# Short-convolution and RG-LRU hybrid block with head norms and projections

A Trainium2 kernel in Tile, and a series of changes to it. Each change is traced through the code, then its result is given.

The kernel normalises 2048 tokens in four chunks of 512, transposes or scales them into `xh` and `xl`, and forms each projection tile in `unit` as 24 matmuls over high and low parts. `pairs` walks convolution and LRU tiles, four chunks each; elementwise work is spread over the vector, scalar and GpSimd engines, and deferred closures place the gate and head-sum matmuls between later units. Squares of every head are summed through slices of `sel` into the single accumulator `norm_ps`, except for convolution tile 7, each chunk of which takes its own tile of `pss`. Gated outputs and head scales pass through DRAM tiles `yd` and `rsd`, and a second phase multiplies their product by `w_out`, adds `x` and normalises. Tags with fixed slot counts bound the buffers, and tracked tile accesses order the engines.

## The reference

~~~python
import math
import jax, jax.numpy as jnp
from jax import lax
import numpy as np
D_MODEL = 1024
BATCH = 1
SEQ = 2048
DEPTH = 1
EXPAND = 2
D_MIX = EXPAND * D_MODEL
D_CONV = D_MIX // 2
D_LRU = D_MIX - D_CONV
N_CONV_HEADS = 8
N_LRU_HEADS = 16
LRU_HEAD_DIM = D_LRU // N_LRU_HEADS
SHORT_CONV_WIDTH = 3
LRU_CONV_WIDTH = 4
RG_LRU_C = 8.0
RMS_EPS = 1e-6
IN_COLS = 4 * D_CONV + 2 * D_LRU
kernel_name = "hymba_shortconv_rglru_hybrid"
def rms_norm(x, g):
    xf = x.astype(jnp.float32)
    xf = xf * lax.rsqrt(jnp.mean(xf * xf, axis=-1, keepdims=True) + RMS_EPS)
    return xf.astype(x.dtype) * g
def headwise_rms_norm(y, n_heads, g):
    b, s, d = y.shape
    yh = y.reshape(b, s, n_heads, d // n_heads).astype(jnp.float32)
    yh = yh * lax.rsqrt(jnp.mean(yh * yh, axis=-1, keepdims=True) + RMS_EPS)
    return yh.reshape(b, s, d).astype(y.dtype) * g
def causal_depthwise_conv(u, w):
    k_width = w.shape[0]
    s = u.shape[1]
    up = jnp.pad(u, ((0, 0), (k_width - 1, 0), (0, 0)))
    out = up[:, 0:s, :] * w[0]
    for k in range(1, k_width):
        out = out + up[:, k:k + s, :] * w[k]
    return out
def short_conv_mixer(b_gate, c_gate, x_in, conv_w):
    return b_gate * causal_depthwise_conv(c_gate * x_in, conv_w)
def _lru_combine(left, right):
    a1, b1 = left
    a2, b2 = right
    return a1 * a2, a2 * b1 + b2
def rg_lru_mixer(x_in, conv_w, conv_b, w_a, b_a, w_i, b_i, lam):
    bsz, s, d = x_in.shape
    u = causal_depthwise_conv(x_in, conv_w) + conv_b
    uh = u.reshape(bsz, s, N_LRU_HEADS, LRU_HEAD_DIM)
    r = jax.nn.sigmoid(jnp.einsum('bshd,hde->bshe', uh, w_a).reshape(bsz, s, d) + b_a)
    i = jax.nn.sigmoid(jnp.einsum('bshd,hde->bshe', uh, w_i).reshape(bsz, s, d) + b_i)
    log_a = RG_LRU_C * r.astype(jnp.float32) * jax.nn.log_sigmoid(lam.astype(jnp.float32))
    a = jnp.exp(log_a)
    mult = jnp.sqrt(-jnp.expm1(2.0 * log_a))
    drive = mult * (i * u).astype(jnp.float32)
    _, h = lax.associative_scan(_lru_combine, (a, drive), axis=1)
    return h.astype(x_in.dtype)
def setup_inputs(seed: int = 0) -> dict:
    key = jax.random.key(seed)
    ks = jax.random.split(key, 16)
    f32 = jnp.float32
    x = jax.random.normal(ks[0], (BATCH, SEQ, D_MODEL), f32)
    ln_g = 1.0 + 0.02 * jax.random.normal(ks[1], (D_MODEL,), f32)
    w_in = jax.random.normal(ks[2], (D_MODEL, IN_COLS), f32) * D_MODEL ** -0.5
    conv_w = jax.random.normal(ks[3], (SHORT_CONV_WIDTH, D_CONV), f32) * SHORT_CONV_WIDTH ** -0.5
    lru_conv_w = jax.random.normal(ks[4], (LRU_CONV_WIDTH, D_LRU), f32) * LRU_CONV_WIDTH ** -0.5
    lru_conv_b = 0.02 * jax.random.normal(ks[5], (D_LRU,), f32)
    w_a = jax.random.normal(ks[6], (N_LRU_HEADS, LRU_HEAD_DIM, LRU_HEAD_DIM), f32) * LRU_HEAD_DIM ** -0.5
    b_a = 0.02 * jax.random.normal(ks[7], (D_LRU,), f32)
    w_i = jax.random.normal(ks[8], (N_LRU_HEADS, LRU_HEAD_DIM, LRU_HEAD_DIM), f32) * LRU_HEAD_DIM ** -0.5
    b_i = 0.02 * jax.random.normal(ks[9], (D_LRU,), f32)
    a_init = jax.random.uniform(ks[10], (D_LRU,), f32, minval=0.9, maxval=0.999)
    lam = jnp.log(a_init) - jnp.log1p(-a_init)
    conv_out_g = 1.0 + 0.02 * jax.random.normal(ks[11], (D_CONV,), f32)
    lru_out_g = 1.0 + 0.02 * jax.random.normal(ks[12], (D_LRU,), f32)
    w_out = jax.random.normal(ks[13], (D_MIX, D_MODEL), f32) * D_MIX ** -0.5
    final_g = 1.0 + 0.02 * jax.random.normal(ks[14], (D_MODEL,), f32)
    return {"x": x, "ln_g": ln_g, "w_in": w_in, "conv_w": conv_w,
            "lru_conv_w": lru_conv_w, "lru_conv_b": lru_conv_b,
            "w_a": w_a, "b_a": b_a, "w_i": w_i, "b_i": b_i, "lam": lam,
            "conv_out_g": conv_out_g, "lru_out_g": lru_out_g,
            "w_out": w_out, "final_g": final_g}
def reference(x, ln_g, w_in, conv_w, lru_conv_w, lru_conv_b, w_a, b_a, w_i, b_i,
              lam, conv_out_g, lru_out_g, w_out, final_g):
    h = x
    for _ in range(DEPTH):
        xn = rms_norm(h, ln_g)
        proj = jnp.einsum('bsd,de->bse', xn, w_in)
        splits = [D_CONV, 2 * D_CONV, 3 * D_CONV, 4 * D_CONV, 4 * D_CONV + D_LRU]
        b_gate, c_gate, x_conv, g_conv, x_lru, g_lru = jnp.split(proj, splits, axis=-1)
        y_conv = short_conv_mixer(b_gate, c_gate, x_conv, conv_w)
        y_conv = headwise_rms_norm(y_conv, N_CONV_HEADS, conv_out_g) * jax.nn.silu(g_conv)
        y_lru = rg_lru_mixer(x_lru, lru_conv_w, lru_conv_b, w_a, b_a, w_i, b_i, lam)
        y_lru = headwise_rms_norm(y_lru, N_LRU_HEADS, lru_out_g) * jax.nn.silu(g_lru)
        y = jnp.concatenate([y_conv, y_lru], axis=-1)
        h = h + jnp.einsum('bse,ed->bsd', y, w_out)
    return rms_norm(h, final_g)
_drawn_inputs = setup_inputs
def setup_inputs(seed=0):
    import zlib
    import numpy as np
    out = dict(_drawn_inputs(seed))
    spreads = {}
    factors = {'ln_g': 2.87,
     'b_a': 8.0,
     'b_i': 8.0,
     'conv_out_g': 32.34,
     'lru_out_g': 32.691,
     'final_g': 8.26,
     'lru_conv_b': 3.058}
    for name, (base, spread) in spreads.items():
        noise = np.random.default_rng([zlib.crc32(name.encode()), seed]).standard_normal(out[name].shape)
        drawn = base * np.exp(spread * noise) if base else spread * noise
        out[name] = __import__('jax').numpy.asarray(drawn.astype(out[name].dtype))
    for name, factor in factors.items():
        out[name] = (out[name] * factor).astype(out[name].dtype)
    return out
~~~

## The kernel

This version passes the check below.

~~~python
from contextlib import ExitStack
import numpy as np
import concourse.bass as bass
import concourse.bacc as bacc
import concourse.tile as tile
from concourse import mybir
from concourse.bass_utils import run_bass_kernel_spmd
from concourse.masks import make_identity
from concourse._compat import with_exitstack
F32 = mybir.dt.float32
F32R = mybir.dt.float32r
AF = mybir.ActivationFunctionType
ALU = mybir.AluOpType
P = 128
D = 1024
S = 2048
C = 512
NC = S // C
NB = C // P
KT = D // P
EPS = 1e-6
LN_G, CW, LW, LB, BA, BI, CG, LG = 0, 8, 32, 64, 72, 80, 88, 96
NPAR = 104
GB, GC, GX, GG, GLX, GLG = 0, 8, 16, 24, 32, 40
@with_exitstack
def hymba_kernel(ctx: ExitStack, tc: tile.TileContext, x, xt, w_in, par, lamc, w_gate, w_out, final_g, out):
    nc = tc.nc
    const = ctx.enter_context(tc.tile_pool(name="const", bufs=1))
    big = ctx.enter_context(tc.tile_pool(name="big", bufs=4))
    rawp = ctx.enter_context(tc.tile_pool(name="rawp", bufs=4))
    small = ctx.enter_context(tc.tile_pool(name="small", bufs=4))
    psu = ctx.enter_context(tc.tile_pool(name="psu", bufs=4, space=bass.MemoryType.PSUM))
    pss = ctx.enter_context(tc.tile_pool(name="pss", bufs=3, space=bass.MemoryType.PSUM))
    psn = ctx.enter_context(tc.tile_pool(name="psn", bufs=1, space=bass.MemoryType.PSUM))
    dram = ctx.enter_context(tc.tile_pool(name="dram", bufs=1, space=bass.MemoryType.DRAM))
    yd = [dram.tile([NB, P, 2 * KT, P], F32, name=f"yd{c}") for c in range(NC)]
    rsd = [dram.tile([NB, 3 * KT, P], F32, name=f"rsd{c}") for c in range(NC)]
    x0 = big.tile([P, NB, D], F32, tag="xl", name="x0")
    for b in range(NB):
        nc.sync.dma_start(x0[:, b, :], x[b * P:(b + 1) * P, :])
    pt = const.tile([P, NPAR], F32, name="pt")
    nc.scalar.dma_start(pt, par)
    ident = const.tile([P, P], F32, name="ident")
    make_identity(nc, ident)
    eps = const.tile([P, 1], F32, name="eps")
    nc.vector.memset(eps, EPS)
    sel = const.tile([P, 3 * P], F32R, name="sel")
    nc.gpsimd.memset(sel.bitcast(F32), 0.0)
    nc.gpsimd.memset(sel.bitcast(F32)[:, P:P + 1], 1.0)
    nc.gpsimd.memset(sel.bitcast(F32)[:64, 2 * P:2 * P + 1], 1.0)
    nc.gpsimd.memset(sel.bitcast(F32)[64:, 2 * P + KT:2 * P + KT + 1], 1.0)
    ones = const.tile([P, P], F32R, name="ones")
    nc.gpsimd.memset(ones.bitcast(F32), 1.0)
    inv_hd = const.tile([P, 1], F32, name="inv_hd")
    nc.vector.memset(inv_hd, 1.0 / 64)
    for c in range(NC):
        nc.vector.memset(inv_hd[32 * c:32 * c + KT, :], 1.0 / 128)
    klam = const.tile([P, KT], F32, name="klam")
    nklam = const.tile([P, KT], F32, name="nklam")
    def make_klam():
        lam = small.tile([P, KT], F32, tag="lam", bufs=1, name="lam")
        nc.sync.dma_start(lam, lamc)
        w = [small.tile([P, KT], F32, tag=f"kl{j}", bufs=1, name="kl") for j in range(4)]
        neg, s, s2, acc = w
        nc.vector.tensor_scalar(out=neg, in0=lam, scalar1=-1.0, scalar2=None, op0=ALU.mult)
        nc.vector.tensor_tensor(out=s, in0=lam, in1=neg, op=ALU.min)
        nc.scalar.activation(out=s, in_=s, func=AF.Exp)
        nc.vector.tensor_scalar(out=acc, in0=s, scalar1=2.0, scalar2=None, op0=ALU.add)
        nc.vector.reciprocal(out=acc, in_=acc)
        nc.vector.tensor_tensor(out=s, in0=s, in1=acc, op=ALU.mult)
        nc.vector.tensor_tensor(out=s2, in0=s, in1=s, op=ALU.mult)
        nc.vector.tensor_scalar(out=acc, in0=s2, scalar1=1.0 / 15, scalar2=1.0 / 13,
                                op0=ALU.mult, op1=ALU.add)
        for k in (11, 9, 7, 5, 3):
            nc.vector.tensor_tensor(out=acc, in0=acc, in1=s2, op=ALU.mult)
            nc.vector.tensor_scalar(out=acc, in0=acc, scalar1=1.0 / k, scalar2=None, op0=ALU.add)
        nc.vector.tensor_tensor(out=acc, in0=acc, in1=s2, op=ALU.mult)
        nc.vector.tensor_tensor(out=acc, in0=acc, in1=s, op=ALU.mult)
        nc.vector.tensor_tensor(out=acc, in0=acc, in1=s, op=ALU.add)
        nc.vector.tensor_scalar(out=neg, in0=neg, scalar1=0.0, scalar2=None, op0=ALU.max)
        nc.vector.scalar_tensor_tensor(out=acc, in0=acc, scalar=2.0, in1=neg,
                                       op0=ALU.mult, op1=ALU.add)
        nc.vector.tensor_scalar(out=nklam, in0=acc, scalar1=8.0, scalar2=None, op0=ALU.mult)
        nc.vector.tensor_scalar(out=klam, in0=acc, scalar1=-8.0, scalar2=None, op0=ALU.mult)
    xh = [None] * NC
    xl = [None] * NC
    norm_ps = psn.tile([P, C], F32, name="norm_ps")
    norm_first = [True]
    wp = ctx.enter_context(tc.tile_pool(name="wp", bufs=3))
    p1 = tc.tile_pool(name="p1", bufs=2)
    work = p1.__enter__()
    def wt(tag, name, bufs=2, dt=F32, n=C):
        return work.tile([P, n], dt, tag=tag, bufs=bufs, name=name)
    def rstd(rs, ss):
        nc.scalar.activation(out=rs, in_=ss, func=AF.Sqrt, scale=1.0 / D, bias=eps)
        nc.vector.reciprocal(out=rs, in_=rs)
    def alloc_xn(c):
        xh[c] = big.tile([P, KT, C], F32R, tag="xh", name=f"xh{c}")
        xl[c] = big.tile([P, KT, C], F32R, tag="xl", name=f"xl{c}")
    def prep_first():
        for b in range(NB):
            ss = small.tile([P, 1], F32, tag="ss", name="ss")
            rs = small.tile([P, 1], F32, tag="rs", name="rs")
            junk = rawp.tile([P, D], F32, tag="raw", name="junk")
            nc.scalar.activation(out=junk, in_=x0[:, b, :], func=AF.Square, accum_out=ss)
            rstd(rs, ss)
            nc.vector.tensor_scalar(out=x0[:, b, :], in0=x0[:, b, :], scalar1=rs, scalar2=0.0,
                                    op0=ALU.mult, op1=ALU.add)
        alloc_xn(0)
        for k in range(KT):
            pool, tag = ((pss, "s"), (psu, "u"))[k % 2]
            tp = pool.tile([P, C], F32, tag=tag, name="tp")
            for b in range(NB):
                nc.tensor.transpose(tp[:, b * P:(b + 1) * P], x0[:, b, k * P:(k + 1) * P], ident)
            g = pt[:, LN_G + k:LN_G + k + 1]
            nc.scalar.activation(out=xh[0][:, k, :], in_=tp, func=AF.Copy, scale=g)
            nc.vector.scalar_tensor_tensor(out=xl[0][:, k, :], in0=tp, scalar=g,
                                           in1=xh[0][:, k, :].bitcast(F32),
                                           op0=ALU.mult, op1=ALU.subtract)
    def load_rows(c):
        rows = []
        for b in range(NB):
            t = rawp.tile([P, D], F32, tag="raw", name="xrow")
            r0 = c * C + b * P
            nc.sync.dma_start(t, x[r0:r0 + P, :])
            rows.append(t)
        return rows
    def load_cols(c):
        cols = []
        cols4 = [work.tile([P, 2, C], F32, tag=tag, bufs=1, name="xcol2") for tag in ("r", "a", "T")]
        for k in range(KT):
            t = cols4[k // 2][:, k % 2, :] if k < 6 else wt("i", "xcol")
            nc.sync.dma_start(t, xt[k * P:(k + 1) * P, c * C:(c + 1) * C])
            cols.append(t)
        return cols
    def prep_sums(rows):
        ss = small.tile([P, NB], F32, tag="ss4", bufs=2, name="ss4")
        rs = small.tile([P, NB], F32, tag="rs4", bufs=2, name="rs4")
        for b in range(NB):
            nc.scalar.activation(out=rows[b], in_=rows[b], func=AF.Square, accum_out=ss[:, b:b + 1])
        rstd(rs, ss)
        rsh = small.tile([P, NB], F32R, tag="rsh", bufs=2, name="rsh")
        nc.vector.tensor_scalar(out=rsh, in0=rs, scalar1=1.0, scalar2=0.0, op0=ALU.mult, op1=ALU.add)
        nc.vector.tensor_tensor(out=rs, in0=rs, in1=rsh.bitcast(F32), op=ALU.subtract)
        dgh = wt("uh", "dgh", dt=F32R)
        dgl = wt("ul", "dgl", dt=F32R)
        for dg, part, eng in ((dgh, rsh.bitcast(F32), nc.vector), (dgl, rs, nc.gpsimd)):
            for b in range(NB):
                eng.tensor_scalar(out=dg[:, b * P:(b + 1) * P], in0=ident,
                                  scalar1=part[:, b:b + 1], scalar2=0.0,
                                  op0=ALU.mult, op1=ALU.add)
        return dgh, dgl
    def prep_chunk(c, dgs, cols):
        rb = pss.tile([P, C], F32, tag="s", name="rb")
        for n in range(2):
            nc.tensor.matmul(rb, ones, dgs[n], start=(n == 0), stop=(n == 1))
        alloc_xn(c)
        for k in range(KT):
            nc.vector.scalar_tensor_tensor(out=cols[k], in0=cols[k],
                                           scalar=pt[:, LN_G + k:LN_G + k + 1], in1=rb,
                                           op0=ALU.mult, op1=ALU.mult)
            nc.scalar.copy(xh[c][:, k, :], cols[k])
            eng = nc.gpsimd if k % 2 else nc.vector
            eng.tensor_tensor(out=xl[c][:, k, :], in0=cols[k],
                                    in1=xh[c][:, k, :].bitcast(F32), op=ALU.subtract)
    def load_w(j):
        raw = rawp.tile([P, D], F32, tag="raw", name="wraw")
        nc.sync.dma_start(raw, w_in[j])
        wh = wp.tile([P, D], F32R, tag="wh", name="wh")
        wl = wp.tile([P, D], F32R, tag="wl", name="wl")
        nc.gpsimd.tensor_scalar(out=wh, in0=raw, scalar1=1.0, scalar2=0.0, op0=ALU.mult, op1=ALU.add)
        nc.gpsimd.tensor_tensor(out=wl, in0=raw, in1=wh.bitcast(F32), op=ALU.subtract)
        return wh, wl
    def unit(w, c):
        wh, wl = w
        ps = psu.tile([P, C], F32, tag="u", name="unit")
        n = 0
        for k in range(KT):
            ks = slice(k * P, (k + 1) * P)
            for lhs, rhs in ((wh[:, ks], xh[c][:, k, :]), (wh[:, ks], xl[c][:, k, :]),
                             (wl[:, ks], xh[c][:, k, :])):
                nc.tensor.matmul(ps, lhs, rhs, start=(n == 0), stop=(n == 3 * KT - 1))
                n += 1
        return ps
    def head_norms(ps, chunks, kt):
        rs = wt("u", "hn", bufs=3)
        nc.scalar.activation(out=rs, in_=ps, func=AF.Sqrt, scale=inv_hd, bias=eps)
        nc.vector.reciprocal(out=rs, in_=rs)
        for c in chunks:
            for r0, r1 in ([(kt, kt + 1)] if kt == KT - 1 else [(0, KT - 1), (KT, 3 * KT)]):
                nc.sync.dma_start(
                    rsd[c][:, r0:r1, :].rearrange("b h t -> h b t"),
                    rs[32 * c + r0:32 * c + r1, :].rearrange("h (b t) -> h b t", b=NB))
    mid, end, late = [], [], []
    def drain(q):
        todo, q[:] = list(q), []
        for f in todo:
            f()
    def finish(c, kt, y, sil, gain, col, row):
        tags = ("uh", "ul") if kt < KT else ("t", "t")
        sqh = wt(tags[0], "sqh", dt=F32R, bufs=2 if kt < KT else NC)
        sql = wt(tags[1], "sql", dt=F32R, bufs=2 if kt < KT else NC)
        nc.scalar.activation(out=sqh, in_=y, func=AF.Square)
        nc.vector.scalar_tensor_tensor(out=sil, in0=y, scalar=gain, in1=sil,
                                       op0=ALU.mult, op1=ALU.mult)
        nc.gpsimd.tensor_tensor(out=y, in0=y, in1=y, op=ALU.mult)
        nc.gpsimd.tensor_tensor(out=sql, in0=y, in1=sqh.bitcast(F32), op=ALU.subtract)
        nc.sync.dma_start(yd[c][:, :, kt, :].rearrange("b p t -> p b t"),
                          sil.rearrange("p (b t) -> p b t", b=NB))
        def sums():
            s0 = col - row
            if kt == KT - 1:
                ps = pss.tile([P, C], F32, tag="s", name="last_norm")
                first, last = True, True
            else:
                ps = norm_ps
                first, last = norm_first[0], (c, kt) == norm_last
                norm_first[0] = False
            nc.tensor.matmul(ps, sel[:, s0:s0 + P], sqh, start=first, stop=False)
            nc.tensor.matmul(ps, sel[:, s0:s0 + P], sql, start=False, stop=last)
            if last:
                head_norms(ps, range(NC) if ps is norm_ps else [c], kt)
        if kt < KT:
            end.append(sums)
        else:
            late.append(lambda: end.append(sums))
    def silu(gps):
        sg = wt("sg", "sg", bufs=3)
        nc.scalar.activation(out=sg, in_=gps, func=AF.Sigmoid)
        nc.vector.tensor_tensor(out=sg, in0=gps, in1=sg, op=ALU.mult)
        return sg
    def conv_a(k, c, wc, wx, prev, first_pair=False):
        cps = unit(wc, c)
        csb = wt("u", "csb", bufs=3)
        nc.scalar.copy(csb, cps)
        if first_pair and c + 1 < NC:
            prep_chunk(c + 1, *staged[c + 1])
            if c + 2 < NC:
                staged[c + 2] = prep_sums(load_rows(c + 2)), load_cols(c + 2)
        drain(mid)
        xps = unit(wx, c)
        drain(end)
        drain(late)
        p = wt("xs", "p", n=C + 4)
        if prev is None:
            nc.gpsimd.memset(p[:, 0:2], 0.0)
        else:
            nc.scalar.copy(p[:, 0:2], prev[:, C:C + 2])
        nc.vector.tensor_tensor(out=p[:, 2:C + 2], in0=xps, in1=csb, op=ALU.mult)
        t = wt("t", "t", bufs=NC)
        cw = [pt[:, CW + 8 * j + k:CW + 8 * j + k + 1] for j in range(3)]
        nc.scalar.activation(out=t, in_=p[:, 0:C], func=AF.Copy, scale=cw[0])
        for j in (1, 2):
            nc.vector.scalar_tensor_tensor(out=t, in0=p[:, j:j + C], scalar=cw[j], in1=t,
                                           op0=ALU.mult, op1=ALU.add)
        return p, t
    def conv_b(k, c, wb, wg, t):
        bps = unit(wb, c)
        nc.vector.tensor_tensor(out=t, in0=bps, in1=t, op=ALU.mult)
        drain(mid)
        gps = unit(wg, c)
        sil = silu(gps)
        drain(end)
        drain(late)
        finish(c, k, t, sil, pt[:, CG + k:CG + k + 1], P, 32 * c + k)
    def load_gate_w(k):
        bd = work.tile([P, 2, P], F32, tag="bd", bufs=1, name="bd")
        bh = work.tile([P, 2, P], F32R, tag="bh", bufs=1, name="bh")
        bl = work.tile([P, 2, P], F32R, tag="bl", bufs=1, name="bl")
        nc.sync.dma_start(bd, w_gate[k])
        nc.gpsimd.tensor_scalar(out=bh, in0=bd, scalar1=1.0, scalar2=0.0, op0=ALU.mult, op1=ALU.add)
        nc.gpsimd.tensor_tensor(out=bl, in0=bd, in1=bh.bitcast(F32), op=ALU.subtract)
        return bh, bl
    def lru(k, c, wx, wg, gw, prev):
        xps = unit(wx, c)
        xs = wt("xs", "xs", n=C + 4)
        if prev is None:
            nc.gpsimd.memset(xs[:, 0:3], 0.0)
        else:
            nc.scalar.copy(xs[:, 0:3], prev[:, C:C + 3])
        nc.scalar.copy(xs[:, 3:C + 3], xps)
        u = wt("u", "u", bufs=3)
        lw = [pt[:, LW + 8 * j + k:LW + 8 * j + k + 1] for j in range(4)]
        nc.vector.tensor_scalar(out=u, in0=xs[:, 0:C], scalar1=lw[0],
                                scalar2=pt[:, LB + k:LB + k + 1], op0=ALU.mult, op1=ALU.add)
        for j in (1, 2, 3):
            nc.vector.scalar_tensor_tensor(out=u, in0=xs[:, j:j + C], scalar=lw[j], in1=u,
                                           op0=ALU.mult, op1=ALU.add)
        st = [wt("uh", "stA", dt=F32R), wt("ul", "stB", dt=F32R)]
        for j, (hi, lo) in enumerate(((slice(0, 64), slice(64, P)), (slice(64, P), slice(0, 64)))):
            nc.scalar.copy(st[j][hi], u[hi])
            nc.vector.tensor_tensor(out=st[j][lo], in0=u[hi], in1=st[j][hi].bitcast(F32),
                                    op=ALU.subtract)
        drain(mid)
        gps = unit(wg, c)
        sil = silu(gps)
        drain(end)
        drain(late)
        mid.append(lambda: lru_gates(k, c, u, st, sil, gw))
        return xs
    hprev = [None]
    pair = {}
    def lru_gates(k, c, u, st, sil, gw):
        if c % 2 == 0:
            pair["r"] = work.tile([P, 2, C], F32, tag="r", bufs=1, name="r")
        r, ig = pair["r"][:, c % 2, :], wt("i", "i")
        for j, (hi, lo) in enumerate(((slice(0, 64), slice(64, P)), (slice(64, P), slice(0, 64)))):
            ps = pss.tile([P, C], F32, tag="s", name="gate")
            for n in range(2):
                nc.tensor.matmul(ps, gw[n][:, j, :], st[j], start=(n == 0), stop=(n == 1))
            for g, src, bias in ((r, hi, BA), (ig, lo, BI)):
                nc.scalar.activation(out=g[hi], in_=ps[src], func=AF.Sigmoid,
                                     bias=pt[src, bias + k:bias + k + 1])
        nc.vector.tensor_tensor(out=u, in0=ig, in1=u, op=ALU.mult)
        batch.append((c, u, sil))
        if c % 2:
            todo, batch[:] = list(batch), []
            lru_scan(k, todo)
    batch = []
    def lru_scan(k, todo):
        r = pair["r"]
        a = work.tile([P, 2, C], F32, tag="a", bufs=1, name="a")
        T = work.tile([P, 2, C], F32, tag="T", bufs=1, name="T")
        nc.scalar.activation(out=T, in_=r, func=AF.Tanh, scale=nklam[:, k:k + 1])
        nc.scalar.activation(out=a, in_=r, func=AF.Exp, scale=klam[:, k:k + 1])
        nc.vector.tensor_tensor(out=r, in0=a, in1=a, op=ALU.mult)
        nc.vector.scalar_tensor_tensor(out=T, in0=r, scalar=1.0, in1=T, op0=ALU.add, op1=ALU.mult)
        nc.scalar.activation(out=T, in_=T, func=AF.Sqrt)
        for j, (c, u, sil) in enumerate(todo):
            h = a[:, j, :]
            nc.vector.tensor_tensor(out=u, in0=T[:, j, :], in1=u, op=ALU.mult)
            init = 0.0 if c == 0 else (hprev[0] if j == 0 else a[:, 0, C - 1:C])
            nc.vector.tensor_tensor_scan(out=h, data0=h, data1=u, initial=init,
                                         op0=ALU.mult, op1=ALU.add)
            if j == 1 and c < NC - 1:
                hprev[0] = small.tile([P, 1], F32, tag="hl", bufs=1, name="hl")
                nc.vector.tensor_copy(hprev[0], h[:, C - 1:C])
        for j, (c, u, sil) in enumerate(todo):
            h = a[:, j, :]
            finish(c, KT + k, h, sil, pt[:, LG + k:LG + k + 1], 2 * P, 32 * c + KT + k)
    woh = [None] * NC
    wol = [None] * NC
    def load_wo(q):
        woh[q] = big.tile([P, NB, D], F32R, tag="xh", name=f"woh{q}")
        wol[q] = big.tile([P, NB, D], F32R, tag="xl", name=f"wol{q}")
        for j in range(NB):
            k = q * NB + j
            raw = rawp.tile([P, D], F32, tag="raw", name="woraw")
            nc.sync.dma_start(raw, w_out[k * P:(k + 1) * P, :])
            nc.scalar.copy(woh[q][:, j, :], raw)
            eng = nc.vector if j % 2 else nc.gpsimd
            eng.tensor_tensor(out=wol[q][:, j, :], in0=raw,
                              in1=woh[q][:, j, :].bitcast(F32), op=ALU.subtract)
    def load_z(tb, half):
        c, b = divmod(tb, NB)
        zz = rawp.tile([P, KT, P], F32, tag="raw", name="zz")
        nc.sync.dma_start(zz, yd[c][b, :, half * KT:(half + 1) * KT, :])
        rs = rawp.tile([P, KT, P], F32, tag="raw", name="zr")
        if half == 0:
            nc.sync.dma_start(rs, rsd[c][b:b + 1, 0:KT, :].broadcast_to((P, KT, P)))
        else:
            nc.sync.dma_start(rs[:64], rsd[c][b:b + 1, KT:2 * KT, :].broadcast_to((64, KT, P)))
            nc.sync.dma_start(rs[64:], rsd[c][b:b + 1, 2 * KT:, :].broadcast_to((64, KT, P)))
        nc.vector.tensor_tensor(out=zz, in0=zz, in1=rs, op=ALU.mult)
        zh = wp.tile([P, KT, P], F32R, tag="wh", name="zh")
        zl = wp.tile([P, KT, P], F32R, tag="wl", name="zl")
        nc.scalar.copy(zh, zz)
        nc.vector.tensor_tensor(out=zl, in0=zz, in1=zh.bitcast(F32), op=ALU.subtract)
        return zh, zl
    z = {}
    pairs = []
    for k in range(KT):
        ab = [("a", k, GC + k, GX + k), ("b", k, GB + k, GG + k)]
        lr = [("l", k, GLX + k, GLG + k)]
        pairs += ab + lr if k == 0 else lr + ab
    norm_last = (NC - 1, 2 * KT - 1)
    wq = [load_w(pairs[0][2]), load_w(pairs[0][3])]
    prep_first()
    staged = {1: (prep_sums(load_rows(1)), load_cols(1))}
    make_klam()
    ts = {}
    for n, (kind, k, j0, j1) in enumerate(pairs):
        w0, w1 = wq
        nxt = pairs[n + 1] if n + 1 < len(pairs) else None
        wq = []
        if kind == "l":
            gw = load_gate_w(k)
        prev = None
        for c in range(NC):
            if kind == "a":
                prev, ts[c] = conv_a(k, c, w0, w1, prev, n == 0)
            elif kind == "l":
                prev = lru(k, c, w0, w1, gw, prev)
            else:
                conv_b(k, c, w0, w1, ts[c])
                if nxt is None:
                    if c < NC - 1:
                        load_wo(c)
                    if c >= 2:
                        z[0, c - 2] = load_z(0, c - 2)
            if nxt is not None and c == 1:
                wq.append(load_w(nxt[2]))
        if nxt is not None:
            wq.append(load_w(nxt[3]))
    drain(end)
    p1.__exit__(None, None, None)
    p2 = ctx.enter_context(tc.tile_pool(name="p2", bufs=2))
    load_wo(NC - 1)
    fg = p2.tile([P, D], F32, tag="fg", bufs=1, name="fg")
    nc.sync.dma_start(fg, final_g.rearrange("(o d) -> o d", o=1).broadcast_to((P, D)))
    def out_mm(ps, z, tb, kts, d):
        ds_ = slice(d * C, (d + 1) * C)
        for k in kts:
            zh, zl = z[tb, k // KT]
            q, j = divmod(k, NB)
            for i, (lhs, rhs) in enumerate(((zh, woh), (zh, wol), (zl, woh))):
                nc.tensor.matmul(ps, lhs[:, k % KT, :], rhs[q][:, j, ds_],
                                 start=(k == 0 and i == 0), stop=(k == 2 * KT - 1 and i == 2))
    def epilogue(tb, ps):
        xr = p2.tile([P, D], F32, tag="xr", name="xr2")
        nc.sync.dma_start(xr, x[tb * P:(tb + 1) * P, :])
        ss = small.tile([P, 2], F32, tag="ss", name="ss2")
        junk = p2.tile([P, D], F32, tag="ob", name="ob")
        for d in range(2):
            ds_ = slice(d * C, (d + 1) * C)
            nc.vector.tensor_tensor(out=xr[:, ds_], in0=ps[d], in1=xr[:, ds_], op=ALU.add)
            nc.scalar.activation(out=junk[:, ds_], in_=xr[:, ds_], func=AF.Square,
                                 accum_out=ss[:, d:d + 1])
        rs = small.tile([P, 1], F32, tag="rs", name="rs2")
        nc.vector.tensor_tensor(out=rs, in0=ss[:, 0:1], in1=ss[:, 1:2], op=ALU.add)
        nc.scalar.activation(out=rs, in_=rs, func=AF.Sqrt, scale=1.0 / D, bias=eps)
        nc.vector.reciprocal(out=rs, in_=rs)
        nc.vector.scalar_tensor_tensor(out=junk, in0=xr, scalar=rs, in1=fg,
                                       op0=ALU.mult, op1=ALU.mult)
        nc.sync.dma_start(out[tb * P:(tb + 1) * P, :], junk)
    NTB = S // P
    z[1, 0] = load_z(1, 0)
    acc = [[psu.tile([P, C], F32, tag="u", name="acc") for _ in range(2)] for _ in range(2)]
    for d in range(2):
        out_mm(acc[0][d], z, 0, range(3 * NB), d)
    for d in range(2):
        out_mm(acc[1][d], z, 1, range(KT), d)
    for d in range(2):
        out_mm(acc[0][d], z, 0, range(3 * NB, 2 * KT), d)
    epilogue(0, acc[0])
    z[1, 1] = load_z(1, 1)
    for d in range(2):
        out_mm(acc[1][d], z, 1, range(KT, 2 * KT), d)
    epilogue(1, acc[1])
    for tb in range(2, NTB):
        z[tb, 0], z[tb, 1] = load_z(tb, 0), load_z(tb, 1)
        ps = [psu.tile([P, C], F32, tag="u", name="acc") for _ in range(2)]
        for d in range(2):
            out_mm(ps[d], z, tb, range(2 * KT), d)
        epilogue(tb, ps)
_OUT_SHAPE = (1, S, D)
def _columns(a):
    a = np.asarray(a).reshape(-1, KT, P)
    return a.transpose(2, 0, 1).reshape(P, -1)
def kernel(**inputs):
    a = {k: np.ascontiguousarray(v) for k, v in inputs.items()}
    w_in = a["w_in"].reshape(KT, P, 6 * KT, P).transpose(2, 1, 0, 3).reshape(6 * KT, P, D)
    wa, wi = a["w_a"], a["w_i"]
    even = (np.arange(2 * KT) % 2 == 0)[:, None, None]
    gate = np.concatenate([np.where(even, wa, wi), np.where(even, wi, wa)], axis=2)
    gate = np.concatenate([gate, gate], axis=1)
    bi = a["b_i"].reshape(KT, 2, 64)[:, ::-1]
    par = np.concatenate([_columns(v) for v in (
        a["ln_g"], a["conv_w"], a["lru_conv_w"], a["lru_conv_b"], a["b_a"], bi,
        a["conv_out_g"], a["lru_out_g"])], axis=1)
    host = {
        "x": a["x"].reshape(S, D),
        "xt": a["x"].reshape(S, D).T,
        "w_in": w_in,
        "par": par,
        "lam": _columns(a["lam"]),
        "w_gate": gate.reshape(KT, 2, P, P).transpose(0, 2, 1, 3),
        "w_out": a["w_out"],
        "final_g": a["final_g"],
    }
    nc = bacc.Bacc("TRN2", target_bir_lowering=False, num_devices=1,
                   dynamic_dma_scratch_size=1024)
    arrays, args = {}, []
    for name, v in host.items():
        v = np.ascontiguousarray(v)
        arrays[f"in_{name}_dram"] = v
        args.append(nc.dram_tensor(f"in_{name}_dram", v.shape, mybir.dt.from_np(v.dtype),
                                   kind="ExternalInput").ap())
    args.append(nc.dram_tensor("out_0_dram", (S, D), F32, kind="ExternalOutput").ap())
    with tile.TileContext(nc) as tc:
        hymba_kernel(tc, *args)
    r = run_bass_kernel_spmd(nc, [arrays], core_ids=[0])
    return r.results[0]["out_0_dram"].reshape(_OUT_SHAPE)
~~~

## The check

Each version is built for the chip and then run in the instruction-level simulator with its race detector on. The run must end, and the outputs must be finite and agree with the reference within bounds. A version can fail by a data race (a PSUM bank conflict among them), a semaphore race, a deadlock, NaN or inf, wrong values, a read of memory that it has not written, or a refusal by the build. The simulator fills memory that was never written with NaN and refuses most reads of bytes that still belong to an earlier tile. Tile gives a tile its slot at its first write; tiles of one tag take their slots in the order in which the code first writes them, while other ready work may be reordered; a deadlock over slots is found when the kernel is built.

## Change 1, to the kernel above

~~~diff
--- before.py
+++ after.py
@@ -191,15 +191,24 @@
                 nc.sync.dma_start(
                     rsd[c][:, r0:r1, :].rearrange("b h t -> h b t"),
                     rs[32 * c + r0:32 * c + r1, :].rearrange("h (b t) -> h b t", b=NB))
-    mid, end, late = [], [], []
-    def drain(q):
-        todo, q[:] = list(q), []
-        for f in todo:
-            f()
+    queue = []
+    def later(halves, f):
+        queue.append([halves, f])
+    def tick():
+        due = []
+        for item in queue:
+            item[0] -= 1
+            if item[0] <= 0:
+                due.append(item)
+        for item in due:
+            queue.remove(item)
+        for item in due:
+            item[1]()
     def finish(c, kt, y, sil, gain, col, row):
-        tags = ("uh", "ul") if kt < KT else ("t", "t")
-        sqh = wt(tags[0], "sqh", dt=F32R, bufs=2 if kt < KT else NC)
-        sql = wt(tags[1], "sql", dt=F32R, bufs=2 if kt < KT else NC)
+        tags = ("t", "t") if kt >= KT and c < 2 else ("uh", "ul")
+        nbuf = NC if kt >= KT and c < 2 else 2
+        sqh = wt(tags[0], "sqh", dt=F32R, bufs=nbuf)
+        sql = wt(tags[1], "sql", dt=F32R, bufs=nbuf)
         nc.scalar.activation(out=sqh, in_=y, func=AF.Square)
         nc.vector.scalar_tensor_tensor(out=sil, in0=y, scalar=gain, in1=sil,
                                        op0=ALU.mult, op1=ALU.mult)
@@ -220,10 +229,7 @@
             nc.tensor.matmul(ps, sel[:, s0:s0 + P], sql, start=False, stop=last)
             if last:
                 head_norms(ps, range(NC) if ps is norm_ps else [c], kt)
-        if kt < KT:
-            end.append(sums)
-        else:
-            late.append(lambda: end.append(sums))
+        later(2 if kt < KT else 4, sums)
     def silu(gps):
         sg = wt("sg", "sg", bufs=3)
         nc.scalar.activation(out=sg, in_=gps, func=AF.Sigmoid)
@@ -237,10 +243,9 @@
             prep_chunk(c + 1, *staged[c + 1])
             if c + 2 < NC:
                 staged[c + 2] = prep_sums(load_rows(c + 2)), load_cols(c + 2)
-        drain(mid)
+        tick()
         xps = unit(wx, c)
-        drain(end)
-        drain(late)
+        tick()
         p = wt("xs", "p", n=C + 4)
         if prev is None:
             nc.gpsimd.memset(p[:, 0:2], 0.0)
@@ -257,11 +262,10 @@
     def conv_b(k, c, wb, wg, t):
         bps = unit(wb, c)
         nc.vector.tensor_tensor(out=t, in0=bps, in1=t, op=ALU.mult)
-        drain(mid)
+        tick()
         gps = unit(wg, c)
         sil = silu(gps)
-        drain(end)
-        drain(late)
+        tick()
         finish(c, k, t, sil, pt[:, CG + k:CG + k + 1], P, 32 * c + k)
     def load_gate_w(k):
         bd = work.tile([P, 2, P], F32, tag="bd", bufs=1, name="bd")
@@ -291,12 +295,11 @@
             nc.scalar.copy(st[j][hi], u[hi])
             nc.vector.tensor_tensor(out=st[j][lo], in0=u[hi], in1=st[j][hi].bitcast(F32),
                                     op=ALU.subtract)
-        drain(mid)
+        tick()
         gps = unit(wg, c)
         sil = silu(gps)
-        drain(end)
-        drain(late)
-        mid.append(lambda: lru_gates(k, c, u, st, sil, gw))
+        tick()
+        later(1, lambda: lru_gates(k, c, u, st, sil, gw))
         return xs
     hprev = [None]
     pair = {}
@@ -402,7 +405,8 @@
                 wq.append(load_w(nxt[2]))
         if nxt is not None:
             wq.append(load_w(nxt[3]))
-    drain(end)
+    while queue:
+        tick()
     p1.__exit__(None, None, None)
     p2 = ctx.enter_context(tc.tile_pool(name="p2", bufs=2))
     load_wo(NC - 1)
~~~

The change replaces the `mid`, `end` and `late` lists with one countdown `queue` advanced by `tick()`, and moves `sqh` and `sql` of the LRU chunks with `c >= 2` from tag `t` to `uh` and `ul`. Two things are to be checked: whether the two slots of `uh` and `ul` can be granted in write order when `lru` follows `lru`, and whether the `norm_last` sums close `norm_ps` after all others.

`pairs` lets LRU follow LRU only from k = 0 to k = 1. There `uh` is first written as st(0,3), st(1,0), sqh 2, sqh 3, st(1,1), st(1,2), and with two slots each tile waits for the one two places before it. sqh 2 needs the gate matmuls of (0,3), emitted just before it in the same `tick()`. sqh 3 needs those of (1,0), one trip later, which read only st(1,0) and `gw`. st(1,1) and st(1,2) need the sums of chunks 2 and 3; four ticks put these at the first `tick()` of c = 2, and they read only `sel`, `sqh` and `sql`. No awaited matmul reads the tile that waits for it or a later one, and `ul` follows the same order.

`norm_last` is (3, 15). Its `finish` runs in the first `tick()` of tile a, k = 7, c = 0, so its sums run at c = 2, behind (2, 15) in `queue`. Chunks 0 and 1 are summed at c = 0, and convolution tile 6 finishes by the end of LRU 7, c = 0. Tile 7 uses `last_norm`. The stop therefore falls on the last matmul into `norm_ps`.

Verdict: it passes the check.

Result: the version passed the check.

## Change 2, to the kernel above

~~~diff
--- before.py
+++ after.py
@@ -127,9 +127,8 @@
         return rows
     def load_cols(c):
         cols = []
-        cols4 = [work.tile([P, 2, C], F32, tag=tag, bufs=1, name="xcol2") for tag in ("r", "a", "T")]
         for k in range(KT):
-            t = cols4[k // 2][:, k % 2, :] if k < 6 else wt("i", "xcol")
+            t = wt(("r", "i", "a", "T")[k % 4], "xcol")
             nc.sync.dma_start(t, xt[k * P:(k + 1) * P, c * C:(c + 1) * C])
             cols.append(t)
         return cols
@@ -160,8 +159,7 @@
                                            scalar=pt[:, LN_G + k:LN_G + k + 1], in1=rb,
                                            op0=ALU.mult, op1=ALU.mult)
             nc.scalar.copy(xh[c][:, k, :], cols[k])
-            eng = nc.gpsimd if k % 2 else nc.vector
-            eng.tensor_tensor(out=xl[c][:, k, :], in0=cols[k],
+            nc.gpsimd.tensor_tensor(out=xl[c][:, k, :], in0=cols[k],
                                     in1=xh[c][:, k, :].bitcast(F32), op=ALU.subtract)
     def load_w(j):
         raw = rawp.tile([P, D], F32, tag="raw", name="wraw")
@@ -199,12 +197,13 @@
     def finish(c, kt, y, sil, gain, col, row):
         tags = ("uh", "ul") if kt < KT else ("t", "t")
         sqh = wt(tags[0], "sqh", dt=F32R, bufs=2 if kt < KT else NC)
+        sq = wt("r", "sq")
         sql = wt(tags[1], "sql", dt=F32R, bufs=2 if kt < KT else NC)
         nc.scalar.activation(out=sqh, in_=y, func=AF.Square)
+        nc.gpsimd.tensor_tensor(out=sq, in0=y, in1=y, op=ALU.mult)
+        nc.gpsimd.tensor_tensor(out=sql, in0=sq, in1=sqh.bitcast(F32), op=ALU.subtract)
         nc.vector.scalar_tensor_tensor(out=sil, in0=y, scalar=gain, in1=sil,
                                        op0=ALU.mult, op1=ALU.mult)
-        nc.gpsimd.tensor_tensor(out=y, in0=y, in1=y, op=ALU.mult)
-        nc.gpsimd.tensor_tensor(out=sql, in0=y, in1=sqh.bitcast(F32), op=ALU.subtract)
         nc.sync.dma_start(yd[c][:, :, kt, :].rearrange("b p t -> p b t"),
                           sil.rearrange("p (b t) -> p b t", b=NB))
         def sums():
@@ -299,11 +298,8 @@
         mid.append(lambda: lru_gates(k, c, u, st, sil, gw))
         return xs
     hprev = [None]
-    pair = {}
     def lru_gates(k, c, u, st, sil, gw):
-        if c % 2 == 0:
-            pair["r"] = work.tile([P, 2, C], F32, tag="r", bufs=1, name="r")
-        r, ig = pair["r"][:, c % 2, :], wt("i", "i")
+        r, ig = wt("r", "r"), wt("i", "i")
         for j, (hi, lo) in enumerate(((slice(0, 64), slice(64, P)), (slice(64, P), slice(0, 64)))):
             ps = pss.tile([P, C], F32, tag="s", name="gate")
             for n in range(2):
@@ -312,32 +308,30 @@
                 nc.scalar.activation(out=g[hi], in_=ps[src], func=AF.Sigmoid,
                                      bias=pt[src, bias + k:bias + k + 1])
         nc.vector.tensor_tensor(out=u, in0=ig, in1=u, op=ALU.mult)
-        batch.append((c, u, sil))
+        T = wt("T", "T")
+        nc.scalar.activation(out=T, in_=r, func=AF.Tanh, scale=nklam[:, k:k + 1])
+        batch.append((k, c, u, r, ig, T, sil))
         if c % 2:
             todo, batch[:] = list(batch), []
-            lru_scan(k, todo)
+            lru_scan(todo)
     batch = []
-    def lru_scan(k, todo):
-        r = pair["r"]
-        a = work.tile([P, 2, C], F32, tag="a", bufs=1, name="a")
-        T = work.tile([P, 2, C], F32, tag="T", bufs=1, name="T")
-        nc.scalar.activation(out=T, in_=r, func=AF.Tanh, scale=nklam[:, k:k + 1])
-        nc.scalar.activation(out=a, in_=r, func=AF.Exp, scale=klam[:, k:k + 1])
-        nc.vector.tensor_tensor(out=r, in0=a, in1=a, op=ALU.mult)
-        nc.vector.scalar_tensor_tensor(out=T, in0=r, scalar=1.0, in1=T, op0=ALU.add, op1=ALU.mult)
-        nc.scalar.activation(out=T, in_=T, func=AF.Sqrt)
-        for j, (c, u, sil) in enumerate(todo):
-            h = a[:, j, :]
-            nc.vector.tensor_tensor(out=u, in0=T[:, j, :], in1=u, op=ALU.mult)
-            init = 0.0 if c == 0 else (hprev[0] if j == 0 else a[:, 0, C - 1:C])
-            nc.vector.tensor_tensor_scan(out=h, data0=h, data1=u, initial=init,
+    def lru_scan(todo):
+        A = []
+        for k, c, u, r, ig, T, sil in todo:
+            a = wt("a", "a")
+            nc.scalar.activation(out=a, in_=r, func=AF.Exp, scale=klam[:, k:k + 1])
+            A.append(a)
+        for (k, c, u, r, ig, T, sil), a in zip(todo, A):
+            nc.vector.tensor_tensor(out=ig, in0=a, in1=a, op=ALU.mult)
+            nc.vector.scalar_tensor_tensor(out=T, in0=ig, scalar=1.0, in1=T, op0=ALU.add, op1=ALU.mult)
+            nc.scalar.activation(out=T, in_=T, func=AF.Sqrt)
+        for (k, c, u, r, ig, T, sil), a in zip(todo, A):
+            nc.vector.tensor_tensor(out=u, in0=T, in1=u, op=ALU.mult)
+            nc.vector.tensor_tensor_scan(out=a, data0=a, data1=u,
+                                         initial=(0.0 if c == 0 else hprev[0][:, C - 1:C]),
                                          op0=ALU.mult, op1=ALU.add)
-            if j == 1 and c < NC - 1:
-                hprev[0] = small.tile([P, 1], F32, tag="hl", bufs=1, name="hl")
-                nc.vector.tensor_copy(hprev[0], h[:, C - 1:C])
-        for j, (c, u, sil) in enumerate(todo):
-            h = a[:, j, :]
-            finish(c, KT + k, h, sil, pt[:, LG + k:LG + k + 1], 2 * P, 32 * c + KT + k)
+            hprev[0] = a
+            finish(c, KT + k, a, sil, pt[:, LG + k:LG + k + 1], 2 * P, 32 * c + KT + k)
     woh = [None] * NC
     wol = [None] * NC
     def load_wo(q):
~~~

The change splits the paired `r`, `a` and `T` tiles into per-chunk tiles, writes the square to a new `sq` in tag `r`, and carries the scan state in `a` itself through `hprev`. Two things are to be checked: whether `hprev[0]` keeps its slot and its unsquared values until the next scan reads it, and whether `r`'s two slots can serve `r`, `sq` and `xcol` in write order.

`finish` now only reads `y`: the square goes to `sq`, so `a` keeps the scanned states. Tag `a` has two slots, and in the second batch of a k the tile of c = 3 takes the slot of c = 1. Its `Exp` stands in the code before the scan of c = 2, which still reads `hprev[0][:, C - 1:C]` from c = 1. That scan is an accessor of the old tile, so the slot is released only after it. The scan needs `a`, `T` and `u` of c = 2 and nothing of c = 3, so it is ready and goes ahead while the `Exp` waits.

Tag `r` is written per batch as r, r, sq, sq. The readers of `r` are the Tanh and the `Exp`, both ahead of `finish`, since `ig` now takes the product of `a` with itself. Each `sq` is freed by the `sql` subtraction right after it. `load_cols` writes `r` at k = 0 and 4; `prep_chunk` of that chunk frees both before the next `load_cols`, and `prep_chunk(3)` precedes the first `sq`.

Verdict: it passes the check.

Result: the version passed the check.

## Change 3, on top of change 2

~~~diff
--- before.py
+++ after.py
@@ -133,21 +133,20 @@
             cols.append(t)
         return cols
     def prep_sums(rows):
-        ss = small.tile([P, NB], F32, tag="ss4", bufs=2, name="ss4")
-        rs = small.tile([P, NB], F32, tag="rs4", bufs=2, name="rs4")
+        ss = small.tile([P, NB], F32, tag="ss4", name="ss4")
+        rs = small.tile([P, NB], F32, tag="rs4", name="rs4")
         for b in range(NB):
             nc.scalar.activation(out=rows[b], in_=rows[b], func=AF.Square, accum_out=ss[:, b:b + 1])
         rstd(rs, ss)
-        rsh = small.tile([P, NB], F32R, tag="rsh", bufs=2, name="rsh")
-        nc.vector.tensor_scalar(out=rsh, in0=rs, scalar1=1.0, scalar2=0.0, op0=ALU.mult, op1=ALU.add)
-        nc.vector.tensor_tensor(out=rs, in0=rs, in1=rsh.bitcast(F32), op=ALU.subtract)
+        dg = wt("sg", "dg", bufs=3)
+        for b in range(NB):
+            nc.gpsimd.tensor_scalar(out=dg[:, b * P:(b + 1) * P], in0=ident,
+                                    scalar1=rs[:, b:b + 1], scalar2=0.0,
+                                    op0=ALU.mult, op1=ALU.add)
         dgh = wt("uh", "dgh", dt=F32R)
         dgl = wt("ul", "dgl", dt=F32R)
-        for dg, part, eng in ((dgh, rsh.bitcast(F32), nc.vector), (dgl, rs, nc.gpsimd)):
-            for b in range(NB):
-                eng.tensor_scalar(out=dg[:, b * P:(b + 1) * P], in0=ident,
-                                  scalar1=part[:, b:b + 1], scalar2=0.0,
-                                  op0=ALU.mult, op1=ALU.add)
+        nc.gpsimd.tensor_scalar(out=dgh, in0=dg, scalar1=1.0, scalar2=0.0, op0=ALU.mult, op1=ALU.add)
+        nc.gpsimd.tensor_tensor(out=dgl, in0=dg, in1=dgh.bitcast(F32), op=ALU.subtract)
         return dgh, dgl
     def prep_chunk(c, dgs, cols):
         rb = pss.tile([P, C], F32, tag="s", name="rb")
@@ -181,7 +180,7 @@
                 n += 1
         return ps
     def head_norms(ps, chunks, kt):
-        rs = wt("u", "hn", bufs=3)
+        rs = wt("a", "hn")
         nc.scalar.activation(out=rs, in_=ps, func=AF.Sqrt, scale=inv_hd, bias=eps)
         nc.vector.reciprocal(out=rs, in_=rs)
         for c in chunks:
@@ -280,7 +279,7 @@
         nc.scalar.copy(xs[:, 3:C + 3], xps)
         u = wt("u", "u", bufs=3)
         lw = [pt[:, LW + 8 * j + k:LW + 8 * j + k + 1] for j in range(4)]
-        nc.vector.tensor_scalar(out=u, in0=xs[:, 0:C], scalar1=lw[0],
+        nc.gpsimd.tensor_scalar(out=u, in0=xs[:, 0:C], scalar1=lw[0],
                                 scalar2=pt[:, LB + k:LB + k + 1], op0=ALU.mult, op1=ALU.add)
         for j in (1, 2, 3):
             nc.vector.scalar_tensor_tensor(out=u, in0=xs[:, j:j + C], scalar=lw[j], in1=u,
~~~

The change builds `dgh` and `dgl` from a full fp32 diagonal `dg` in tag `sg`, moves the `head_norms` tile to tag `a`, and runs the first LRU convolution tap on `nc.gpsimd`. Two things are to be checked: whether `head_norms` takes an `a` slot only after the scans have finished with it, and whether `dgh` plus `dgl` still carries `rs` on the diagonal at full precision.

`head_norms` is called once for `norm_last`, (3, 15), and four times for `kt == KT - 1`. The last `lru_scan` runs in `drain(mid)` of tile a, k = 7, c = 0; `late` and `end` carry the (3, 15) sums to the close of c = 1. The two slots of `a` then hold chunks 2 and 3 of k = 7. The first `hn` takes chunk 2's slot, whose accessors include the chunk 3 scan through `hprev[0]` and the reads in `finish`, all earlier in the code. The next takes chunk 3's slot, which no later scan reads. After that each `hn` waits for the DMAs out of an older one. `wt("a", "hn")` also has the default two buffers of the tag.

`dg` is `ident` times `rs[:, b:b + 1]` in fp32: each token's factor on the diagonal and zeros elsewhere. `dgh` is its F32R rounding and `dgl` the subtracted remainder, so both `ones` matmuls add up to `rs` in every row of `rb`. The three `dg` tiles fill the three slots of `sg` before `silu` first writes that tag, and the `dgh` and `dgl` instructions free them.

The first tap on `nc.gpsimd` reads `xs` and `pt`, both in SBUF, which that engine may access.

Verdict: it passes the check.

Result: the version passed the check.

## Change 4, on top of change 1

~~~diff
--- before.py
+++ after.py
@@ -139,16 +139,15 @@
         for b in range(NB):
             nc.scalar.activation(out=rows[b], in_=rows[b], func=AF.Square, accum_out=ss[:, b:b + 1])
         rstd(rs, ss)
-        rsh = small.tile([P, NB], F32R, tag="rsh", bufs=2, name="rsh")
-        nc.vector.tensor_scalar(out=rsh, in0=rs, scalar1=1.0, scalar2=0.0, op0=ALU.mult, op1=ALU.add)
-        nc.vector.tensor_tensor(out=rs, in0=rs, in1=rsh.bitcast(F32), op=ALU.subtract)
+        dg = wt("sg", "dg", bufs=3)
+        for b in range(NB):
+            nc.gpsimd.tensor_scalar(out=dg[:, b * P:(b + 1) * P], in0=ident,
+                                    scalar1=rs[:, b:b + 1], scalar2=0.0,
+                                    op0=ALU.mult, op1=ALU.add)
         dgh = wt("uh", "dgh", dt=F32R)
         dgl = wt("ul", "dgl", dt=F32R)
-        for dg, part, eng in ((dgh, rsh.bitcast(F32), nc.vector), (dgl, rs, nc.gpsimd)):
-            for b in range(NB):
-                eng.tensor_scalar(out=dg[:, b * P:(b + 1) * P], in0=ident,
-                                  scalar1=part[:, b:b + 1], scalar2=0.0,
-                                  op0=ALU.mult, op1=ALU.add)
+        nc.gpsimd.tensor_scalar(out=dgh, in0=dg, scalar1=1.0, scalar2=0.0, op0=ALU.mult, op1=ALU.add)
+        nc.gpsimd.tensor_tensor(out=dgl, in0=dg, in1=dgh.bitcast(F32), op=ALU.subtract)
         return dgh, dgl
     def prep_chunk(c, dgs, cols):
         rb = pss.tile([P, C], F32, tag="s", name="rb")
@@ -160,8 +159,7 @@
                                            scalar=pt[:, LN_G + k:LN_G + k + 1], in1=rb,
                                            op0=ALU.mult, op1=ALU.mult)
             nc.scalar.copy(xh[c][:, k, :], cols[k])
-            eng = nc.gpsimd if k % 2 else nc.vector
-            eng.tensor_tensor(out=xl[c][:, k, :], in0=cols[k],
+            nc.gpsimd.tensor_tensor(out=xl[c][:, k, :], in0=cols[k],
                                     in1=xh[c][:, k, :].bitcast(F32), op=ALU.subtract)
     def load_w(j):
         raw = rawp.tile([P, D], F32, tag="raw", name="wraw")
~~~

The change builds an fp32 diagonal `dg` in tag `sg` on `nc.gpsimd`, splits it into `dgh` and `dgl` there, and sends every `xl` subtraction of `prep_chunk` to `nc.gpsimd`. Two things are to be checked: whether `sg`'s three slots can serve `dg` and `silu` in write order, and whether `dgh` plus `dgl` reproduces the diagonal of `rs` that the `rb` matmuls need.

`dg` is written three times: by `prep_sums` for chunk 1 before the loop, for chunk 2 in `conv_a` at c = 0 and for chunk 3 at c = 1. `silu` first writes `sg` in `conv_b` of the second pair, so the three diagonals fill the three slots and the fourth to sixth writes are `sg` tiles of chunks 0 to 2. Each `dg` is read only by the `dgh` and `dgl` instructions. Those of chunk 3 need the first `uh` and `ul` slots again, and the `rb` matmuls in `prep_chunk(1)` free them at c = 0. Every `dg` is thus released without waiting on a `silu`.

For block b, `dg` holds `ident` times `rs[:, b:b + 1]` plus 0.0, which is the exact factor on the diagonal and zero elsewhere. `dgh` rounds it to F32R, and `dgl` stores `dg` minus `dgh`. The two matmuls with `ones` accumulate both into `rb`, so each column sums to its token's factor. The `xl` subtractions now on `nc.gpsimd` read `cols` and `xh`, both in SBUF; `rb` in PSUM is still read by `nc.vector`.

Verdict: it passes the check.

Result: the version passed the check.

## Change 5, on top of change 3

~~~diff
--- before.py
+++ after.py
@@ -196,13 +196,12 @@
     def finish(c, kt, y, sil, gain, col, row):
         tags = ("uh", "ul") if kt < KT else ("t", "t")
         sqh = wt(tags[0], "sqh", dt=F32R, bufs=2 if kt < KT else NC)
-        sq = wt("r", "sq")
         sql = wt(tags[1], "sql", dt=F32R, bufs=2 if kt < KT else NC)
         nc.scalar.activation(out=sqh, in_=y, func=AF.Square)
-        nc.gpsimd.tensor_tensor(out=sq, in0=y, in1=y, op=ALU.mult)
-        nc.gpsimd.tensor_tensor(out=sql, in0=sq, in1=sqh.bitcast(F32), op=ALU.subtract)
         nc.vector.scalar_tensor_tensor(out=sil, in0=y, scalar=gain, in1=sil,
                                        op0=ALU.mult, op1=ALU.mult)
+        nc.gpsimd.tensor_tensor(out=y, in0=y, in1=y, op=ALU.mult)
+        nc.gpsimd.tensor_tensor(out=sql, in0=y, in1=sqh.bitcast(F32), op=ALU.subtract)
         nc.sync.dma_start(yd[c][:, :, kt, :].rearrange("b p t -> p b t"),
                           sil.rearrange("p (b t) -> p b t", b=NB))
         def sums():
~~~

The change drops the `sq` tile from `finish` and has `nc.gpsimd` square `y` in place before `sql` is formed from it. Two things are to be checked: whether `sqh` and `sil` are computed from `y` before the square overwrites it, and whether `hprev[0][:, C - 1:C]` holds the last scan state when the next `tensor_tensor_scan` reads it.

In `finish` the scalar engine's Square writes `sqh` from `y`, and the vector instruction writes `sil` from `y`; both stand before the `nc.gpsimd` product with `out=y`. The overwrite is tracked against those two reads, so it waits for them. `sql` is then `y` squared minus `sqh`, and the head sums and the gated output of the chunk at hand are formed from its `y` as intended.

In `lru_scan` the loop body runs the scan into `a`, sets `hprev[0] = a`, and calls `finish(c, KT + k, a, ...)`. The tile passed as `y` is the tile kept in `hprev[0]`. The product therefore replaces all 512 states in it, column C - 1 included, before the next pass emits its scan. That scan reads `hprev[0][:, C - 1:C]` after the tracked write, so its initial value is the square of the last state, with its sign lost. Only c = 0 starts from 0.0. The scans of c = 1, 2 and 3 each start from a squared state, and the LRU channels go wrong from token 512 on, most of all just after each chunk boundary, before the decay in `data0` has worn the error off.

Verdict: it gives wrong values.

Result: the version gave wrong values.

~~~text
output 0 (1, 2048, 1024): relative error 2.066e-01 (under 2e-2 is asked for); farthest at (0, 541, 182): -25.296920776367188 for 7.590910911560059
~~~

## Change 6, on top of change 3

~~~diff
--- before.py
+++ after.py
@@ -206,7 +206,7 @@
         nc.sync.dma_start(yd[c][:, :, kt, :].rearrange("b p t -> p b t"),
                           sil.rearrange("p (b t) -> p b t", b=NB))
         def sums():
-            s0 = col - row
+            s0 = P - row
             if kt == KT - 1:
                 ps = pss.tile([P, C], F32, tag="s", name="last_norm")
                 first, last = True, True
~~~

The change computes the offset `s0` into `sel` inside `sums` from `P` and `row`, no longer using the argument `col`. Two things are to be checked: whether the `sel` slice for convolution heads puts the sum over all partitions in `row`, and whether the slice for LRU tiles puts each 64-partition head's sum in its own row, `row` and `row + KT`.

`sel` holds ones in column `P` for all partitions, in column `2 * P` for partitions 0 to 63 and in column `2 * P + KT` for 64 to 127. `conv_b` passes `P` as `col` and 32c + k as `row`. The slice starts at `P - row`, so its column `row` is column `P`, and it ends below `2 * P`. Every convolution sum still lands in `row` alone.

`lru_scan` passes `2 * P` and a `row` of 32c + 8 + k, between 8 and 111. The slice now covers `P - row` up to `2 * P - row - 1`, at most column 247, so the half columns 256 and 264 are never in it. Output `row` receives the sum over both heads, and output `row + KT` picks column 136, which is zero. Rows 32c + 16 to 32c + 23 of `norm_ps` get nothing but zeros. `head_norms` turns them into 1 over the root of `EPS`, which is 1000, and `load_z` multiplies partitions 64 to 127 by that. The heads on partitions 0 to 63 are divided by a norm of two heads, so all 16 LRU heads are scaled wrongly.

Verdict: it gives wrong values.

Result: the version gave wrong values.

~~~text
output 0 (1, 2048, 1024): relative error 1.004e+00 (under 2e-2 is asked for); farthest at (0, 1161, 194): 17.78826332092285 for -26.824230194091797
~~~
